# A change to a kernel

A Trainium2 kernel in raw Bass. Each change is traced through the code before it is run; then its result is given, and at the end why.

## The inputs

From the reference program:

~~~python
D_MODEL = 1024
BATCH = 1
SEQ = 1024
DEPTH = 1
N_META = 16
GLA_WIDTH = D_MODEL // 2
GLA_HEADS = 4
GLA_DV = GLA_WIDTH // GLA_HEADS
GLA_DK = GLA_DV // 2
GLA_QK = GLA_HEADS * GLA_DK
GATE_RANK = 16
GATE_NORM = 16.0
CHUNK = 64
SUB = 16
CONV_CH = D_MODEL - GLA_WIDTH
CONV_K = 3
D_FF = 4 * D_MODEL
EPS = 1e-6
PROJ_SIZES = (GLA_QK, GLA_QK, GLA_WIDTH, GLA_WIDTH, GATE_RANK, CONV_CH, CONV_CH, CONV_CH)
PROJ_WIDTH = 2 * GLA_QK + 2 * GLA_WIDTH + GATE_RANK + 3 * CONV_CH
_first_inputs = first_inputs
_narrow_inputs = first_inputs
HEAD_DIM = 64
W_FOX = (D_MODEL * 3 // 8) // HEAD_DIM * HEAD_DIM
N_HEADS_FOX = W_FOX // HEAD_DIM
CONV_CH_2 = D_MODEL // 4
W_DIL = D_MODEL - W_FOX - CONV_CH_2
N_HEADS_DIL = W_DIL // HEAD_DIM
DILATION_PAIRS = ((128, 1), (512, 4), (2048, 16))
CONV_K_2 = 31
FFN_CONV_K = 3
D_FF_2 = ((8 * D_MODEL // 3 + 127) // 128) * 128
Q_BLOCK = 128
OFF_QA = 0
OFF_KA = OFF_QA + W_FOX
OFF_VA = OFF_KA + W_FOX
OFF_FA = OFF_VA + W_FOX
def setup_inputs(seed=0):
    out = dict(first_inputs(seed))
    for name, value in second_inputs(seed + 1).items():
        if name != "x":
            out[name + "_2"] = value
    for name, value in third_inputs(seed + 2).items():
        if name != "x":
            out[name + "_3"] = value
    return out
def setup_inputs(seed=0):
    import zlib
    import numpy as np
    out = dict(_drawn_inputs(seed))
    spreads = {}
    factors = {'norm1_pre_3': 3.638, 'norm1_post_3': 3.91, 'b_pool_3': 3.636}
    for name, (base, spread) in spreads.items():
        noise = np.random.default_rng([zlib.crc32(name.encode()), seed]).standard_normal(out[name].shape)
        drawn = base * np.exp(spread * noise) if base else spread * noise
        out[name] = jnp.asarray(drawn.astype(out[name].dtype))
    for name, factor in factors.items():
        out[name] = (out[name] * factor).astype(out[name].dtype)
    return out
~~~

## The kernel

This version passes the check below. Parts that the changes do not touch are left out, as marked.

~~~python
from contextlib import ExitStack
import numpy as np
import concourse.bass as bass
from concourse import mybir
F = mybir.dt.float32
R = mybir.dt.float32r
BF = mybir.dt.bfloat16
U8 = mybir.dt.uint8
ALU = mybir.AluOpType
ACT = mybir.ActivationFunctionType
AX = mybir.AxisListType
MUL, ADD, SUB, MAX, MIN = ALU.mult, ALU.add, ALU.subtract, ALU.max, ALU.min
P = 128
S = 1024
# ... lines 15 to 21 left out
DN = {"up": "dn", "fa1_": "fa2_", "fup": "fdn"}
UP = {dn: t for t, dn in DN.items()}
NQ = {"up": 16, "fa1_": 16, "fup": 22}
ORD = {"up": 2, "fa1_": 3, "fup": 2}
SZ = {"up": [8, 4, 4, 8, 8], "fa1_": [8, 4, 4, 8, 8], "fup": [8, 8, 6]}
FST = {t: [sum(z[:g]) for g in range(len(z))] for t, z in SZ.items()}
# ... lines 28 to 37 stand in the diff
NEG = -1e30
W2 = 6
COLS = {}
def _columns():
    at = 0
# ... lines 43 to 53 left out
        self.sem, self.step, self.n, self.at = sem, step, 0, {}
    def inc(self, *names):
        self.n += self.step
        for name in names:
            assert self.at.get(name, self.n) == self.n, name
            self.at[name] = self.n
        return self.sem, self.step
# ... lines 61 to 67 left out
    def wait_ge(self, sem, value):
        if value > self.passed.get(sem.name, 0):
            self.passed[sem.name] = value
            self.e.wait_ge(sem, value)
# ... lines 72 to 80 left out
def v3(ap, n):
    return ap.rearrange("p (a b) -> p a b", a=n)
def half(hf):
    return slice(512 * hf, 512 * hf + 512)
def blk(c):
    return slice(P * c, P * c + P)
def stream(d):
# ... lines 88 to 96 left out
        plan(f"cb{m}", d["w_in"][12 + m])
    def phases(up, dn, t):
# ... lines 99 to 104 stand in the diff
        plan(f"wo{m}", d["w_out"][m])
    phases("w_up", "w_down", "up")
# ... lines 107 to 140 left out
def sub(ap, li):
    w, lo = (2 * LEVELS[li], LEVELS[li]) if li < 7 else (2, li - 7)
# ... lines 143 to 173 left out
def build(nc, d, out):
    ctx = ExitStack()
    with ctx:
# ... lines 177 to 179 left out
        XO, HO = base, base + 32768
        GO = HO + 65536
        WO = GO + 65536
        RO = WO + 24576
        TO = RO + 4096
        CO = TO + 12288
        def at(name, off, shape, dt=F):
            return nc.alloc_sbuf_tensor_at(name, list(shape), dt, offset=off)
# ... lines 188 to 194 left out
        def unit(name, region, n, shape, dt=F):
            return at(name, region + 4096 * n, shape, dt)
        X = at("X", XO, [P, 8, S])
        HH, HL = at("HH", HO, [P, 8, S], R), at("HL", HO + 32768, [P, 8, S], R)
        GH, GL = at("GH", GO, [P, 8, S], R), at("GL", GO + 32768, [P, 8, S], R)
# ... lines 200 to 203 left out
        T = [at(f"T{i}", TO + 4096 * i, [P, S]) for i in range(3)]
        ps = [ctx.enter_context(nc.psum_tensor(f"ps{i}", [P, 1024], F)) for i in range(3)]
        misc = ctx.enter_context(nc.psum_tensor("ps3", [P, 1024], F))
# ... lines 207 to 240 left out
        Q, K, B = (unit(n, GO, i, [P, 2, S]) for n, i in (("Q", 0), ("K", 2), ("B", 4)))
        V, D, AT = unit("V", GO, 6, [P, 8, 512]), unit("D", GO, 10, [P, 2, S]), unit("AT", GO, 12, [P, 4, S])
        XL = [unit("XL0", XO, 0, [P, 2, S]), unit("XL1", XO, 2, [P, 2, S])]
# ... lines 244 to 309 left out
        widx = {name: i for i, (name, ap, sp_) in enumerate(wl)}
# ... lines 311 to 317 left out
        HXF, HF, GF = unit("HXF", HO, 0, [P, 8, S]), unit("HF", HO, 8, [P, 8, S]), unit("GF", GO, 8, [P, 8, S])
        OAT = {"p4": GO, "p7": GO + 16384, "p5": GO + 32768, "p6": GO + 49152}
        OH = {p: at(f"OH{p}", OAT[p], [P, 4, 512], R) for p in OAT}
        OL = {p: at(f"OL{p}", OAT[p] + 8192, [P, 4, 512], R) for p in OAT}
        OF = {p: at(f"OF{p}", OAT[p] + 8192, [P, 4, 512]) for p in OAT}
        AR = [T[1], RT, T[2]]
# ... lines 324 to 330 stand in the diff
            if name == "fa2_4_7":
                return HL[:, 0, :]
            if name in SPLIT:
# ... lines 334 to 343 left out
        def part(t, n, p):
            a, b = pair_of(t, n)
            if p in ("p5", "p6", "p3"):
                i = ("p5", "p6", "p3").index(p) + 3 * (n % 2)
                return (HXF[:, i, half(1)], HH[:, i, half(1)]) if i < 4 else (HF[:, i - 4, half(1)], HL[:, i - 4, half(1)])
            name, h = {"p1": (a, 0), "p2": (a, 1), "p7": (b, 0), "p4": (b, 1)}[p]
            return raw_of(name)[:, half(h)], wlo_of(name)[:, half(h)]
# ... lines 351 to 356 stand in the diff
            k, h = {"p1": (k, 0), "p2": (k + 4, 0), "p3": (k + 4, 1)}[p]
            return HH[:, k, half(h)], HL[:, k, half(h)]
        WAS = {t: [x for x in (tile_name(t, f) for f in range(2 * ORD[t])) if x in ridx][-2:] for t in DN}
        def corners(t, n):
            xz, yw = ps[slot[t + " xz"]], ps[slot[t + " yw"]]
            return xz[:, half(0)], xz[:, half(1)], yw[:, half(0)], yw[:, half(1)]
# ... lines 363 to 375 stand in the diff
            return dma["h0" if ORD[t] == 2 else "h2"](f"{t}h 28" if ORD[t] == 2 else f"{t}h 30")
        def spilled(t, f):
            return dma[f"h{f % 4}"](f"{t}h {f}")
# ... lines 379 to 383 left out
        def following(t, n):
            return widx["{}{}_{}".format(DN[t], *divmod(n + 1, 8))]
# ... lines 386 to 388 left out
        slot = {}
# ... lines 390 to 420 left out
        def freed(g):
            for c in (dv, ac):
                if "free " + g in c.at:
                    return c("free " + g)
            return dv("free " + g)
# ... lines 426 to 448 left out
        def tensor(e):
# ... lines 450 to 452 left out
            held = [None] * 3
            turn = [0]
# ... lines 455 to 470 left out
            def weights(name, nk, m=P):
                lo = [wlo_of(name)[:, m * k:m * k + m] for k in range(nk)]
# ... lines 473 to 475 left out
            def begin(name, hi, lo, toks, nk, k0=0, m=P, ks=None, between=None):
                whi_, wlo_ = weights(name, nk, m)
                o_ = take(name)
# ... lines 479 to 511 left out
            def halves(names, hi, lo, toks, nk, k0=0, between=None, along=False):
                parts = []
                for hf in range(2):
                    order = [(n, k) for k in range(4) for n in (0, 1)] + [(2, k) for k in range(4)] if along and hf == 0 else []
                    order += [(n, k) for k in range(len(order) // 3, nk) for n in range(len(names))] if along else [(n, k) for n in range(len(names)) for k in range(nk)]
                    for n, k in order:
# ... lines 518 to 520 left out
                        o_, whi_, wlo_ = parts[n]
# ... lines 522 to 530 left out
            def fast(t, n):
                bx, bz, by, bw = corners(t, n)
                bank = {"p1": bx, "p2": bx, "p5": bz, "p3": bz, "p6": by, "p7": by, "p4": bw}
                for j, p in enumerate(PARTS):
                    q.wait_ge(*po(f"{t}lo {n} {p}"))
# ... lines 536 to 541 left out
                    elif n > ORD[t]:
                        q.wait_ge(*ac(f"fupc11a {n - 1}") if (t, p) == ("fup", "p1") else dv({"p1": f"{t}c11 {n - 1}", "p5": f"{t}c12a {n - 1}", "p6": f"{t}u3 {n - 1}", "p4": f"{t}c21a {n - 1}"}[p]))
                    wh, wl_ = wh_of(t, 7 * (n - ORD[t]) + j), part(t, n, p)[1]
                    for k in range(4):
                        if n == ORD[t] and p in OAT:
                            q.wait_ge(*either(f"{t}o{p[1]}l {k}"))
                        hi, lo = operand(p, k)
                        e.matmul(bank[p], wh[:, blk(k)], hi, start=k == 0 and p not in ("p2", "p7", "p3"), stop=False, skip_group_check=True)
                        e.matmul(bank[p], wh[:, blk(k)], lo, start=False, stop=False, skip_group_check=True)
                        i = e.matmul(bank[p], wl_[:, blk(k)], hi, start=False, stop=k == 3, skip_group_check=True)
# ... lines 552 to 563 stand in the diff
            def sums_half(n, hf, at_, *tok):
                for t in tok:
# ... lines 566 to 616 left out
            def spread(g, r, tok):
                o_ = take(g)
# ... lines 619 to 628 left out
            def turn8(g, src, *tok):
                o_ = take(g)
# ... lines 631 to 641 left out
            def h1(k):
# ... lines 643 to 649 left out
            for m in range(2):
                o_ = take(f"z{m}")
# ... lines 652 to 662 left out
            def fills(name):
                for x in FILL.get(name, ()):
                    a = x[1] if len(x) > 1 else 0
                    if x[0] == "pair":
                        t_ = x[2]
                        g = f"at{a}{t_}"
                        o_ = take(g)
# ... lines 670 to 679 left out
                    elif x[0] == "meta":
                        o_ = take("kdm")
# ... lines 682 to 687 left out
                    elif x[0] == "kv":
                        o_ = take(f"kv{a}")
# ... lines 690 to 701 left out
                    elif x[0] == "front":
                        o_ = take(f"o{a}")
# ... lines 704 to 715 left out
                    elif x[0] == "back":
                        o_ = take(f"oT{a}")
# ... lines 718 to 1022 left out
            def pool_out(m):
                o_ = take(f"yb{m}")
# ... lines 1025 to 1035 left out
            def spatial(m):
                o_ = take(f"sp{m}")
# ... lines 1038 to 1077 left out
                    spread_half("nf", 0, misc, dv("nf r1 h0"))
            job("fa1_3", hhs, hls, lambda k: [], 8, between=lambda k: k == 2 and spread_half("nx", 1, misc, dv("nx r1 h1")))
# ... lines 1080 to 1086 stand in the diff
            for n_, (t_, tok) in enumerate(((T[2], dv("nf acc5 h1")), (T[1], ac("nf sq6 h1")), (T[0], ac("nf sq7 h1")))):
                q.wait_ge(*tok)
# ... lines 1089 to 1092 left out
        def scalar(e):
# ... lines 1094 to 1097 left out
            def highs(upto):
                while todo and widx[todo[0]] <= upto:
                    name = todo.pop(0)
                    q.wait_ge(*dma[f"w{widx[name] % 4}"](name))
                    t = UP.get(name.split("0_")[0])
                    if name == "fa1_0":
                        q.wait_ge(*dv("zu3"))
# ... lines 1105 to 1111 stand in the diff
                        q.wait_ge(*pe(f"{t}{NQ[t] - 1} p3"))
                    elif ridx[name] >= 2:
                        q.wait_ge(*pe(ring[ridx[name] - 2]))
                    e.activation(whi_of(name), v3(raw_of(name), 2) if name in SPLIT else raw_of(name), ACT.Copy).then_inc(*ac.inc("hi " + name))
# ... lines 1116 to 1164 left out
            def high(n, x, dst, *tok, scale=1.0):
                for t in tok:
                    q.wait_ge(*t)
                e.activation(dst, x, ACT.Copy, scale=scale).then_inc(*ac.inc(n))
# ... lines 1169 to 1177 left out
            def fast_hi(t, w):
                n, p = w // 7 + ORD[t], PARTS[w % 7]
                a, b = pair_of(t, n)
                if p in ("p1", "p2"):
                    q.wait_ge(*dma[f"w{widx[a] % 4}"](a))
                elif p == "p4":
                    q.wait_ge(*dma[f"w{widx[b] % 4}"](b))
                else:
                    q.wait_ge(*either(f"{t}s{p[1]} {n}"))
                if w > 3:
                    q.wait_ge(*pe(f"{t}{(w - 4) // 7 + ORD[t]} {PARTS[(w - 4) % 7]}"))
                else:
                    q.wait_ge(*pe(WAS[t][w // 2]))
                e.activation(wh_of(t, w), part(t, n, p)[0], ACT.Copy).then_inc(*ac.inc(f"{t}hi {n} {p}"))
            def fast_s(t, n):
                q.wait_ge(*pe(f"{t}{n} p1"))
                if t != "fup":
                    q.wait_ge(*spilled(t, earlier(t, n, 1)))
                elif n == ORD[t]:
                    q.wait_ge(*dv("cv1b"))
                elif n == ORD[t] + 1:
                    q.wait_ge(*spilled(t, 1))
                else:
                    q.wait_ge(*dv(f"fupcvb {n - 2}"))
                e.activation(hidden(t, n)[1][:, 1, :], corners(t, n)[0], ACT.Copy).then_inc(*ac.inc(f"{t}s {n}"))
# ... lines 1203 to 1208 left out
                    q.wait_ge(*ac.now())
                e.activation(x, x, ACT.Square).then_inc(*ac.inc(f"{t}sq {f}"))
# ... lines 1211 to 1216 stand in the diff
                m = ORD[t]
                for n in range(m, 16):
                    for j in range(7):
# ... lines 1220 to 1222 left out
                            fast_square(t, n - 1, 1, bias)
                        elif j == 1:
# ... lines 1225 to 1240 stand in the diff
                q.wait_ge(*dv(f"fupc21 {n}" if hf else f"fupc12 {n}"))
                q.wait_ge(*dv(f"fupc22 {n}" if hf else f"fupc11 {n}"))
# ... lines 1243 to 1246 left out
                e.activation(v3(o[:], 2), x, ACT.Identity, scale=col("ffn_w", 3 * f + 2), bias=col("ffn_b", f)).then_inc(*ac.inc(f"fupci{hf} {n}"))
            def conv_out(n):
                q.wait_ge(*dv(f"fupcvb {n}"))
                e.activation(TX, v3(ps[slot["fup cv"]][:], 2), ACT.Copy).then_inc(*ac.inc(f"fupbo {n}"))
# ... lines 1251 to 1336 left out
            def fills(name, only=None):
                for x in FILL.get(name, ()):
# ... lines 1339 to 1353 left out
                    elif x[0] == "front":
                        o_ = ps[slot[f"o{a}"]]
# ... lines 1356 to 1685 left out
            def mixed(m, hf=None):
                h = slice(0, S) if hf is None else half(hf)
                tag = "" if hf is None else f" h{hf}"
                o_ = ps[slot[f"wo3{m}"]][:, h]
# ... lines 1690 to 1745 left out
            def on_last7(m):
                square("nf", m, X[:, m, :], dv(f"fa2_ x4 {m}"), *([spilled("fa1_", f) for f in (28, 29, 30, 31)] if m == 0 else []))
                e.activation(X[:, m, :], X[:, m, :], ACT.Copy, scale=gains[:, 24 + m:25 + m]).then_inc(*ac.inc(f"xg {m}"))
# ... lines 1749 to 1777 left out
            for w in (2, 3):
                fast_hi("fa1_", w)
# ... lines 1780 to 1795 stand in the diff
                    q.wait_ge(*dv(f"fa2_ x4 {m} h{hf}"))
                    q.wait_ge(*dv(f"nf acc{m - 2}" if m < 7 else f"nf acc5 h{hf}"))
                    e.activation(T[(m - 1) % 2][:, h], X[:, m, h], ACT.Square).then_inc(*ac.inc(f"nf sq{m} h{hf}"))
                    e.activation(X[:, m, h], X[:, m, h], ACT.Copy, scale=gains[:, 24 + m:25 + m]).then_inc(*ac.inc(f"xg {m} h{hf}"))
                root_half("nf", hf, 512)
        def vector(e):
            q = Waits(e)
            def tt(o, a, b, op, *names):
                e.tensor_tensor(o, a, b, op).then_inc(*dv.inc(*names))
# ... lines 1805 to 1808 left out
            def by_rt(g, dst, *names):
                q.wait_ge(*pe(g))
                e.tensor_tensor(dst, ps[slot[g]][:], RT[:], MUL).then_inc(*dv.inc("free " + g, *names))
            def low(n, x, g, hi, dst):
                q.wait_ge(*ac(n.replace("hl", "hh")))
                e.scalar_tensor_tensor(out=dst, in0=x, scalar=g, in1=hi.bitcast(F), op0=MUL, op1=SUB).then_inc(*dv.inc(n))
# ... lines 1815 to 1899 left out
            def level(li):
                hsz = LEVELS[li]
                nb = S // (2 * hsz)
                bv, dv_, qv, kv, xv = (t[:].rearrange("p t (n w) -> p (t n) w", w=2 * hsz) for t in (B, D, Q, K, XL[li % 2]))
# ... lines 1904 to 2008 left out
            def to_x(name, m, *names):
                q.wait_ge(*pe(name))
                tt(X[:, m, :], ps[slot[name]][:], X[:, m, :], ADD, "free " + name, *names)
# ... lines 2012 to 2061 left out
            def fast_step(t, n, p, bias):
# ... lines 2063 to 2065 left out
                if p == "p6":
                    q.wait_ge(*ac(f"{t}s {n}"))
                    if n > ORD[t]:
                        q.wait_ge(*spilled(t, earlier(t, n, 0)))
# ... lines 2070 to 2084 left out
                    q.wait_ge(*dv.now())
                    finish(ha[:, 1, :], ha[:, 1, :], 1, bias, f"{t}c12 {n}")
# ... lines 2087 to 2106 stand in the diff
                to_x(f"wo{m}", m, f"x2 {m}")
                if m:
# ... lines 2109 to 2117 left out
            def row_step(n):
                for k in range(8):
                    for f in ADAS[n]:
                        w_, part_ = AR[f % 3][:, blk(k)], misc[:, 512 + P * (f % 4):640 + P * (f % 4)]
                        if k == 0:
                            q.wait_ge(*dma[f"ar{f % 3}"](f"ada{f}"))
                            q.wait_ge(*(dv(f"red ada{f - 4}") if f > 3 else ac("n2 rt")))
                            e.tensor_scalar(part_, w_, SC[:, 0:1], None, MUL).then_inc(*dv.inc(f"row{f} 0"))
# ... lines 2126 to 2471 left out
            def row2_step(n):
                for k in range(8):
                    for f in BROWS[n]:
                        w_, part_ = AR2[f % 4][:, blk(k)], misc[:, 512 + P * (f % 4):640 + P * (f % 4)]
# ... lines 2476 to 2551 left out
            for m in range(4):
# ... lines 2553 to 2565 left out
                for j in range(m + 1):
                    s_ = 1 << j
                    o_ = (a_, b_)[j % 2]
# ... lines 2569 to 2679 left out
            q.wait_ge(*pe("wo37"))
            operands1("fa1_")
# ... lines 2682 to 2689 stand in the diff
                    stt(OF["p6"][:, i, :], X[:, i + 4, half(1)], fc_gain(i + 4), OF["p5"][:, i, :], MUL, SUB, f"fa1_o6f {i}")
                    return
# ... lines 2692 to 2694 left out
            def fresh_low(p, i):
                q.wait_ge(*dv({"p5": f"fa1_o6f {i}", "p6": f"fa1_o7f {i}", "p4": f"fa1_o4f {i}", "p7": f"fa1_o7f {i}"}[p]))
# ... lines 2697 to 2702 left out
            q.wait_ge(*ac("nx rt"))
            for f in (1, 0, 2):
                drain("fa1_", f, True)
# ... lines 2706 to 2710 left out
            drain("fa1_", 3, True)
# ... lines 2712 to 2714 left out
            drain("fa1_", 4, True)
            for i in range(4):
# ... lines 2717 to 2728 stand in the diff
                name = f"fa2_4_{m}"
                q.wait_ge(*pe(name if hf else name + " h0"))
                q.wait_ge(*dv(f"fa2_ x3 {m}"))
# ... lines 2732 to 2762 left out
        def gpsimd(e):
# ... lines 2764 to 2767 left out
            def lows(upto):
                while todo and widx[todo[0]] <= upto:
                    name = todo.pop(0)
                    if name in LOW_V:
                        continue
                    q.wait_ge(*ac("hi " + name))
                    if name in SPLIT:
                        e.tensor_tensor(v3(wlo_of(name), 2), v3(raw_of(name), 2), whi_of(name).bitcast(F), SUB).then_inc(*po.inc("lo " + name))
                        continue
                    e.tensor_tensor(wlo_of(name), raw_of(name), whi_of(name).bitcast(F), SUB).then_inc(*po.inc("lo " + name))
            def behind(name):
                lows(widx[name] + 2)
            def tt(o, a, b, op, *names):
                e.tensor_tensor(o, a, b, op).then_inc(*po.inc(*names))
# ... lines 2782 to 2786 left out
            def low(n, x, hi, dst, tok):
                q.wait_ge(*tok)
                tt(dst, x, hi.bitcast(F), SUB, n)
# ... lines 2790 to 2821 left out
            def row_tile(name, vec, *tok):
                w_ = raw_of(name).rearrange("p (k m) -> p k m", k=8)
                q.wait_ge(*dma[f"w{widx[name] % 4}"](name))
# ... lines 2825 to 2827 left out
            def fast_lo(t, w):
                n, p = w // 7 + ORD[t], PARTS[w % 7]
                x, o = part(t, n, p)
                q.wait_ge(*ac(f"{t}hi {n} {p}"))
                if p in ("p1", "p4", "p5"):
                    q.wait_ge(*either(f"{t}s6 {n}"))
# ... lines 2834 to 2845 stand in the diff
                if n < LAST[t]:
                    lows(following(t, max(1, n)))
# ... lines 2848 to 2917 left out
            lows(widx[tile_name("fup", 2 * ORD["fup"] - 1)])
# ... lines 2919 to 2933 left out
            low("y3l1", UU[:, 1, :], HH[:, 1, :], HL[:, 1, :], ac("y3h1"))
            behind("zu3")
# ... lines 2936 to 2942 stand in the diff
                for k in (0, 1, 3, 4, 6):
# ... lines 2944 to 2946 left out
        def sync(e):
            q = Waits(e)
            w_todo = list(range(len(wl)))
            def load(sem_name, o, i, name):
                e.dma_start(o, i).then_inc(*dma[sem_name].inc(name))
            def loads(upto):
# ... lines 2953 to 2958 stand in the diff
                    dst = raw_of(name)
                    if len(ap.shape) == 3:
                        dst = dst.rearrange("p (k m) -> p k m", k=ap.shape[1])
                    load(f"w{j % 4}", dst, ap, name)
# ... lines 2963 to 2983 left out
            def gates(c):
                if c > 1:
                    q.wait_ge(*po(f"yl c{c - 2}"))
# ... lines 2987 to 2991 left out
            for m in range(4):
                for n in ("cc", "cx", "cb"):
# ... lines 2994 to 3000 left out
                    elif m == 3 and n == "cx":
                        q.wait_ge(*po("yl c7"))
# ... lines 3003 to 3011 left out
                if m < 3:
                    q.wait_ge(*dv(f"yc{m}"))
# ... lines 3014 to 3028 left out
            def reload(t, f, k, up, *tok):
                for x in tok:
# ... lines 3031 to 3036 stand in the diff
                    if t == "fup" and f == 3:
                        spill(t, 0, v3(T[CT[0][1]][:], 2), dv("fups0"))
                    behind(tile_name(t, f))
                    if f and t != "fup":
                        spill(t, f - 1, v3(T[(f - 1) % 3][:], 2), at_of(f"{t}s{f - 1}"))
                if t == "fup":
# ... lines 3043 to 3062 stand in the diff
                    spill(t, z, hidden(t, z)[0], dv(f"fups{z}"))
# ... lines 3064 to 3073 left out
            def row_load(f):
                q.wait_ge(*dv("red ada%d" % (f - 3) if f > 2 else "upc12 15"))
                if f in (0, 2):
                    q.wait_ge(*dma["h1" if f == 0 else "h2"]("uph 29" if f == 0 else "uph 30"))
                load(f"ar{f % 3}", AR[f % 3][:], d["w_ada"][f], f"ada{f}")
            fast_all("up")
            for n in range(40):
                if n > 32:
                    q.wait_ge(*dv(f"dn x4 {n - 33}"))
# ... lines 3083 to 3133 left out
            def row2_load(f):
# ... lines 3135 to 3139 left out
                else:
                    q.wait_ge(*(spilled("fup", late) if f % 4 in (1, 2) else dv(f"fupcvb {late}")))
# ... lines 3142 to 3162 left out
                behind(f"wo3{m}")
            for k in range(8):
# ... lines 3165 to 3174 stand in the diff
            for hf in range(2):
                for k in range(8):
# ... lines 3177 to 3179 left out
        (pe, ac, dv, po), dma = counts(Draft)
# ... lines 3181 to 3183 left out
        (pe, ac, dv, po), dma = counts(Count)
# ... lines 3185 to 3190 left out
        def _(e):
            sync(e)
        @block.scalar
        def _(e):
            scalar(e)
        @block.vector
        def _(e):
            vector(e)
        @block.gpsimd
        def _(e):
            gpsimd(e)
        @block.tensor
        def _(e):
# ... lines 3204 to 3309 left out
~~~

## The check

Each version is built for the chip and then run in the instruction-level simulator with its race detector on. The run must end, and the outputs must be finite and agree with the reference within bounds. A version can fail by a data race, a semaphore race, a deadlock, NaN or inf, wrong values, a read of memory that it has not written, or a refusal by the build. The simulator fills memory that was never written with NaN and refuses most reads of bytes that still belong to an earlier tile. The race detector takes semaphore waits and drains, with what follows from them, as order. Queue order serves between TensorE's matmuls and transposes, except in the row-tile case below; on another engine it does not order a compute instruction's write after an earlier compute instruction's read, whatever the distance. It also counts as data races, when nothing orders them, two engines on one PSUM bank and 32-partition quadrant, reads included; two matmuls from different row tiles of one tiling mode into one bank and quadrant; and two Pool instructions in which different Q7 cores both read or both write the same 16 partitions, the cores being counted from each operand's start partition. A wait on an engine's compute instruction covers its earlier compute instructions. Most reads of SBUF or PSUM bytes last written under another tensor's name are refused, padding included.

## Change 1, to the kernel above

~~~diff
--- before.py
+++ after.py
@@ -28,10 +28,24 @@
 LAST = {t: 8 * len(SZ[t]) - 1 for t in SZ}
 BROWS = [[4]] + [[3 * n + 2, 3 * n + 3, 3 * n + 4] for n in range(1, 14)] + [[]] * 10
 assert sum(BROWS, []) == list(range(4, 44))
+BLOCKS = (((1, 0), (1, 1), 1, (0, 0), None, 0, ((1, 0, 1), (1, 1, -1))),
+          ((1, 1), None, 0, (1, 0), (0, 0), -1, ((0, 0, 1), (1, 0, 1))),
+          ((0, 0), (0, 1), 1, (1, 1), None, 0, ((0, 0, -1), (0, 1, 1))),
+          ((0, 1), (1, 1), -1, (1, 0), (1, 1), 1, ((0, 0, 1),)),
+          ((0, 0), (1, 1), 1, (0, 0), (1, 1), 1, ((0, 0, 1), (1, 1, 1))),
+          ((1, 0), (0, 0), -1, (0, 0), (0, 1), 1, ((1, 1, 1),)),
+          ((0, 0), None, 0, (0, 1), (1, 1), -1, ((0, 1, 1), (1, 1, 1))))
+NK = 12
+NSTEP = len(BLOCKS) * NK
+BORDER = ([(k, j) for a in (0, 2) for k in (0, 1) for j in (a, a + 1)] + [(k, j) for k in range(2, NK - 2) for j in range(4)]
+          + [(k, j) for a in (0, 2) for k in (NK - 2, NK - 1) for j in (a, a + 1)])
+WPLACE = [v % 4 for v in range(NSTEP // 2 - 2)] + [1, 2]
+def writers(i, h):
+    return [b for b in range(len(BLOCKS)) if (i, h) in [o[:2] for o in BLOCKS[b][6]]]
 def tile_name(t, f):
     return f"fup{'ab'[f % 2]}{f // 2}" if t == "fup" else f"{t}{f}"
 FAST = {tile_name(t, f) for t in DN for f in range(2 * ORD[t], 2 * NQ[t])}
-SPLIT = ("dn0_0", "fa2_0_0", "fdn0_0")
+SPLIT = ("dn0_0", "fdn0_0")
 LOW_V = ("fa1_1", "fa1_2", "fa1_3")
 EARLY = ("qa1", "qa2", "ka0", "ka1")
 LEVELS = (64, 32, 16, 8, 4, 2, 1)
@@ -99,6 +113,8 @@
         for f in range(2 * NQ[t]):
             plan(tile_name(t, f), d[up][NQ[t] * (f % 2) + f // 2 if t == "fup" else f])
         for g, z in enumerate(SZ[t]):
+            if t == "fa1_" and g < 4:
+                continue
             for m in range(8):
                 plan(f"{DN[t]}{g}_{m}", d[dn][m, :, FST[t][g] * P:(FST[t][g] + z) * P])
     for m in range(8):
@@ -324,7 +340,15 @@
         TB = [HF[:, 2:4, half(1)], v3(T[1][:], 2), v3(T[2][:], 2), v3(T[0][:], 2)]
         TB2 = [v3(x[:], 2) for x in (RT, T[2], T[1], T[0])]
         AR2 = [T[2], RT, T[1], T[0]]
+        TB3 = [HF[:, 2:4, half(1)], v3(T[0][:], 2), v3(T[1][:], 2), v3(T[2][:], 2)]
         TX = TB[0]
+        GXF = unit("GXF", GO, 0, [P, 8, S])
+        BU = {(0, 0): [GF[:, k // 2, half(k % 2)] for k in range(NK)], (1, 0): [GXF[:, k // 2, half(k % 2)] for k in range(NK)],
+              (1, 1): [HXF[:, k, half(1)] for k in range(4, 8)] + [HF[:, k, half(1)] for k in (4, 5, 6, 7, 0, 1, 2, 3)],
+              (0, 1): [HXF[:, k, half(0)] for k in range(4, 8)] + [HF[:, k, half(0)] for k in range(4, 8)] + [HXF[:, k, half(1)] for k in range(4)]}
+        wplace = (WO, TO + 4096, WO + 8192, RO)
+        WF = [at(f"WF{i}", a, [P, 2048]) for i, a in enumerate(wplace)]
+        WR = [at(f"WR{i}", a, [P, 2048], R) for i, a in enumerate(wplace)]
         hsc = nc.dram_tensor("hsc", (32, P, S), F, kind="Internal").ap()
         def whi_of(name):
             n = int(np.prod(wl[widx[name]][1].shape[1:]))
@@ -351,6 +375,23 @@
         def wh_of(t, w):
             return at_whi[(ridx[WAS[t][0]] + w % 4 // 2) % 2][w % 2]
         at_whi = [[whi[i][:, half(h)] for h in range(2)] for i in range(2)]
+        def wblock(s, x, rounded=False):
+            v, k = divmod(s, 2)
+            return (WR if rounded else WF)[WPLACE[v]][:].rearrange("p (x j k m) -> p x j k m", x=2, j=4, k=2)[:, x, :, k, :]
+        def bring(s):
+            return HH[:, s % 4, half(0)], HL[:, s % 4, half(0)]
+        def bbank(b, j):
+            n = (4 * b + j) % 6
+            return ps[slot[f"S{n // 2}"]][:, half(n % 2)]
+        def btoken(b, j, i, h):
+            name = f"S+ {b} {j} {i}{h}"
+            return ac(name) if name in ac.at else dv(name)
+        def bload_of(l, h, k):
+            return dma[f"hr{k}"](f"S{l}{h} {k}")
+        def wload_of(s):
+            return dma[f"sg{WPLACE[s // 2]}"](f"SW {s // 2}")
+        def gf_sem(k):
+            return f"yc{k}" if k < 4 else f"yl{k - 4}"
         def operand(p, k):
             if p in OAT:
                 return OH[p][:, k, :], OL[p][:, k, :]
@@ -363,13 +404,13 @@
         def rowt(f):
             return (adat2 if f // 2 % 2 else adat)[:, f % 2, :]
         def hidden(t, n):
-            b, i = TB2 if t == "fup" else TB, (n - ORD[t]) % 2
+            b, i = {"fup": TB2, "fa1_": TB3, "up": TB}[t], (n - ORD[t]) % 2
             return b[2 * i], b[2 * i + 1]
         def earlier(t, n, hf):
             m = ORD[t]
             if n > m + 1:
                 return 2 * n - 4 + hf
-            return None if (n, hf) == (m, 0) else max(f for f in range(2 * m) if f % 3 == {(m, 1): 1, (m + 1, 0): 2, (m + 1, 1): 0}[n, hf])
+            return None if (n, hf) == (m, 0) else max(f for f in range(2 * m) if f % 3 == ({(m, 1): 1, (m + 1, 0): 2, (m + 1, 1): 0} if t == "up" else {(m, 1): 0, (m + 1, 0): 1, (m + 1, 1): 2})[n, hf])
         def last_tx(t):
             if t == "fup":
                 return dv("fups21")
@@ -552,12 +593,38 @@
                     freed_ = {"p2": pair_of(t, n)[:1], "p7": pair_of(t, n)[1:]}.get(p, ())
                     i.then_inc(*pe.inc(f"{t}{n} {p}", *freed_))
             def fast_all(t):
-                for g in (" yw", " xz") if t == "fup" else (" xz", " yw"):
+                for g in (" xz", " yw") if t == "up" else (" yw", " xz"):
                     take(t + g)
                 for n in range(ORD[t], NQ[t]):
                     fast(t, n)
                     if (t, n) == ("fup", ORD[t]):
                         take("fup cv")
+            def blocks(t):
+                slot["S1"], slot["S2"] = slot[t + " yw"], slot[t + " xz"]
+                slot["S0"] = 3 - slot["S1"] - slot["S2"]
+                q.wait_ge(*freed(held[slot["S0"]]))
+                for b, (wx, wy, ws, bu, bv, bs, outs) in enumerate(BLOCKS):
+                    for k, j in BORDER:
+                        s = NK * b + k
+                        o_, n = bbank(b, j), 4 * b + j
+                        if k == 0:
+                            if n > 5:
+                                for i, h, sg in BLOCKS[(n - 6) // 4][6]:
+                                    q.wait_ge(*btoken(*divmod(n - 6, 4), i, h))
+                            elif n > 1:
+                                q.wait_ge(*freed(t + (" yw" if n < 4 else " xz")))
+                        q.wait_ge(*dv(f"S lT {s}"))
+                        q.wait_ge(*po(f"S lW {s}"))
+                        (hi, lo), wh, wl_ = bring(s), wblock(s, 1, True)[:, j, :], wblock(s, 0, True)[:, j, :]
+                        e.matmul(o_, wh, hi, start=k == 0, stop=False, skip_group_check=True)
+                        e.matmul(o_, wh, lo, start=False, stop=False, skip_group_check=True)
+                        i_ = e.matmul(o_, wl_, hi, start=False, stop=k == NK - 1, skip_group_check=True)
+                        done_ = ([f"S {s}"] if j == 3 else []) + ([f"SM {b} {j // 2}"] if k == NK - 1 and j % 2 else [])
+                        if done_:
+                            i_.then_inc(*pe.inc(*done_))
+                for n in range(3):
+                    held[slot[f"S{n}"]] = f"S{n}"
+                turn[0] = slot["S2"]
             def down(t, n):
                 g, j = divmod(n, 8)
                 job(f"{DN[t]}{g}_{j}", hhs if g % 2 else ghs, hls if g % 2 else gls, lambda k: [either(f"{DN[t]}l {FST[t][g] + k}")], SZ[t][g])
@@ -1080,7 +1147,8 @@
             for f in range(4, 2 * ORD["fa1_"]):
                 job(f"fa1_{f}", hhs, hls, lambda k: [], 8)
             fast_all("fa1_")
-            for n in range(37):
+            blocks("fa1_")
+            for n in range(32, 37):
                 down("fa1_", n)
             halves(["fa2_4_5", "fa2_4_6", "fa2_4_7"], ghs, gls, lambda k, hf: [either(f"fa2_l {24 + k}")], 8, between=tail)
             q.wait_ge(*ac("nf sd h0"))
@@ -1105,7 +1173,9 @@
                     elif name in ("wo37", "fa1_3"):
                         q.wait_ge(*pe("sp3"))
                     elif name == "fa2_4_7":
-                        q.wait_ge(*pe("fa2_3_7"))
+                        q.wait_ge(*pe(f"S {NSTEP - 1}"))
+                    elif name in ("fa2_4_0", "fa2_4_1"):
+                        q.wait_ge(*pe("fa1_15 p3"))
                     elif name in SPLIT:
                         q.wait_ge(*pe(f"{t}{NQ[t] - 2} p6"))
                     elif t and name[-3:] in ("0_1", "0_2"):
@@ -1211,6 +1281,39 @@
             def high_down(t, f, k, up):
                 x, o = (HF, HH) if up else (GF, GH)
                 high(f"{DN[t]}h {f}", x[:, k, :], o[:, k, :], dma[f"hr{k if up else 8 + k}"](f"{t}hr {f}"))
+            def block_copy(s):
+                b, k = divmod(s, NK)
+                x = BLOCKS[b][4] or BLOCKS[b][3]
+                q.wait_ge(*bload_of(*x, k))
+                q.wait_ge(*(dv(f"S lT {s - 2}") if s > 1 else ac("nx rt")))
+                e.activation(misc[:, half(s % 2)], BU[x][k], ACT.Copy).then_inc(*ac.inc(f"S cp {s}"))
+            def block_highs(s):
+                b, k = divmod(s, NK)
+                wx, wy, ws, bu, bv, bs, outs = BLOCKS[b]
+                if bv:
+                    q.wait_ge(*dv(f"S sT {s}"))
+                q.wait_ge(*pe(f"S {s - 4}" if s > 3 else "fa1_15 p1"))
+                e.activation(bring(s)[0], misc[:, half(s % 2)] if bv else BU[bu][k], ACT.Copy).then_inc(*ac.inc(f"S hT {s}"))
+                q.wait_ge(*(po(f"S sW {s}") if wy else wload_of(s)))
+                e.activation(wblock(s, 1, True), wblock(s, 0), ACT.Copy).then_inc(*ac.inc(f"S hW {s}"))
+            def block_out(b, part_):
+                for i, h, sg in BLOCKS[b][6]:
+                    if b == writers(i, h)[0] and sg > 0:
+                        for j in (2 * part_, 2 * part_ + 1):
+                            q.wait_ge(*pe(f"SM {b} {part_}"))
+                            q.wait_ge(*dma[f"x{4 * i + j}"]("spill2"))
+                            e.activation(X[:, 4 * i + j, half(h)], bbank(b, j), ACT.Copy).then_inc(*ac.inc(f"S+ {b} {j} {i}{h}"))
+            def block_step(s):
+                if s + 1 < NSTEP:
+                    block_copy(s + 1)
+                block_highs(s)
+                if s > NK and s % NK in (2, 3):
+                    block_out(s // NK - 1, s % NK - 2)
+                if s > 65 and s % 2 == 0 and s < 82:
+                    k = (s - 66) // 2
+                    high(f"fa2_h {24 + k}", GF[:, k, :], GH[:, k, :], dma[gf_sem(k)](f"fa1_hr {24 + k}"), dv(f"S sT {4 * NK - 1}"))
+                if s == 81:
+                    highs(widx["fa2_4_0"])
             def fast_all(t, bias=None):
                 for w in range(0 if t == "up" else 4, 4):
                     fast_hi(t, w)
@@ -1225,16 +1328,23 @@
                             fast_s(t, n)
                             if n > m:
                                 fast_square(t, n - 1, 0, bias)
-                        if (n, j) == (15, 1):
+                        if t == "fa1_":
+                            if (n, j) == (15, 3):
+                                block_copy(0)
+                            elif n == 15 and j > 3:
+                                block_step(j - 4)
+                        elif (n, j) == (15, 1):
                             highs(following(t, -1))
                         elif (n, j) == (15, 4):
                             for k in range(8):
                                 q.wait_ge(*pe(f"{t}15 p4" if k < 4 else f"{t}15 p7"))
                                 high_down(t, k, k, 0)
-                highs(following(t, 0))
+                if t == "up":
+                    highs(following(t, 0))
                 fast_square(t, 15, 1, bias)
                 fast_square(t, 15, 0, bias)
-                highs(following(t, 1))
+                if t == "up":
+                    highs(following(t, 1))
             def conv_in(n, hf):
                 x, f = hidden("fup", n)[hf], NPAIR * hf + n
                 o = ps[slot["fup cv"]]
@@ -1780,16 +1890,12 @@
             relu(5)
             fa1_square(5)
             fast_all("fa1_", bias7)
-            for n in range(40):
-                g, j = divmod(n, 8)
+            for s in range(3, NSTEP):
+                block_step(s)
+            for n in range(32, 40):
                 down("fa1_", n)
-                if g == 0:
-                    q.wait_ge(*pe(f"fa2_0_{j}"))
-                    q.wait_ge(*dma[f"x{j}"]("spill2"))
-                    q.wait_ge(*dv("nx acc7 h1"))
-                    e.activation(X[:, j, :], ps[slot[f"fa2_0_{j}"]][:], ACT.Copy).then_inc(*ac.inc(f"fa2_ x0 {j}", f"free fa2_0_{j}"))
-                elif g == 4 and 0 < j < 6:
-                    on_last7(j - 1)
+                if 32 < n < 38:
+                    on_last7(n - 33)
             for hf in range(2):
                 h = half(hf)
                 for m in (5, 6, 7):
@@ -2087,20 +2193,66 @@
             def low_down(t, k):
                 q.wait_ge(*ac(f"{DN[t]}h {k}"))
                 tt(GL[:, k, :], GF[:, k, :], GH[:, k, :].bitcast(F), SUB, f"{DN[t]}l {k}")
+            def block_sum(s):
+                b, k = divmod(s, NK)
+                wx, wy, ws, bu, bv, bs, outs = BLOCKS[b]
+                if bv:
+                    q.wait_ge(*ac(f"S cp {s}"))
+                    q.wait_ge(*bload_of(*bu, k))
+                    tt(misc[:, half(s % 2)], BU[bu][k], misc[:, half(s % 2)], ADD if bs > 0 else SUB, f"S sT {s}")
+            def block_low(s):
+                hi, lo = bring(s)
+                q.wait_ge(*pe(f"S {s - 4}" if s > 3 else "fa1_15 p1"))
+                q.wait_ge(*ac(f"S cp {s}"))
+                q.wait_ge(*ac(f"S hT {s}"))
+                tt(lo, misc[:, half(s % 2)], hi.bitcast(F), SUB, f"S lT {s}")
+            def block_out(b, part_):
+                q.wait_ge(*pe(f"SM {b} {part_}"))
+                for j in (2 * part_, 2 * part_ + 1):
+                    for i, h, sg in BLOCKS[b][6]:
+                        x, w = X[:, 4 * i + j, half(h)], writers(i, h)
+                        names = [f"S+ {b} {j} {i}{h}"]
+                        if (b, i, h) in ((6, 0, 1), (6, 1, 1)):
+                            names.append(f"fa2_ x3 {4 * i + j}")
+                        if j in (1, 3) and (b, i, h) == (6, 1, 1):
+                            names.append(f"free S{j // 2}")
+                        elif (b, j) == (5, 3):
+                            names.append("free S2")
+                        if b > w[0]:
+                            q.wait_ge(*btoken(w[w.index(b) - 1], j, i, h))
+                            tt(x, x, bbank(b, j), ADD if sg > 0 else SUB, *names)
+                        elif sg < 0:
+                            q.wait_ge(*dma[f"x{4 * i + j}"]("spill2"))
+                            e.tensor_scalar(x, bbank(b, j), -1.0, None, MUL).then_inc(*dv.inc(*names))
+            def block_step(s):
+                if s < NSTEP:
+                    block_sum(s)
+                if s:
+                    block_low(s - 1)
+                if s > NK and s % NK in (3, 4):
+                    block_out(s // NK - 1, s % NK - 3)
+                if s > 69 and s % 4 == 2:
+                    k = (s - 70) // 4 * 2 + 1
+                    q.wait_ge(*ac(f"fa2_h {24 + k}"))
+                    tt(GL[:, k, :], GF[:, k, :], GH[:, k, :].bitcast(F), SUB, f"fa2_l {24 + k}")
             def fast_all(t, bias=False):
                 for n in range(ORD[t], 16):
                     if n < 15:
                         fast_sums(t, n + 1)
                     fast_step(t, n, "p6", bias)
                     fast_step(t, n, "p7", bias)
-                    if n == 15:
+                    if n == 15 and t == "up":
                         low_down(t, 1)
                     fast_step(t, n, "p2", bias)
-                    if n == 15:
+                    if n == 15 and t == "up":
                         low_down(t, 3)
                         low_down(t, 5)
                         low_down(t, 7)
+                    elif n == 15:
+                        block_step(1)
                     fast_step(t, n, "p4", bias)
+                    if n == 15 and t == "fa1_":
+                        block_step(2)
                     fast_step(t, n, "p3", bias)
             for m in range(8):
                 q.wait_ge(*dma[f"x{m}"]("load2"))
@@ -2682,8 +2834,6 @@
             factors_half("nx", 1)
             def on_last7(m):
                 square_sum("nf", m)
-            def first_copy_x(j):
-                return ac(f"fa2_ x0 {j}")
             def fresh(p, i):
                 if p == "p6":
                     q.wait_ge(*ac(f"fa1_o5f {i}"))
@@ -2717,12 +2867,15 @@
                 fresh_low("p7", i)
             drain("fa1_", 5, True)
             fast_all("fa1_", True)
-            for n in range(8, 40):
-                g, j = divmod(n, 8)
-                q.wait_ge(*(dv(f"fa2_ x{g - 1} {j}") if g > 1 else first_copy_x(j)))
-                if n < 37:
-                    to_x(f"fa2_{g}_{j}", j, f"fa2_ x{g} {j}")
-                if g == 4 and 0 < j < 6:
+            for s in range(3, NSTEP + 1):
+                block_step(s)
+            block_out(6, 0)
+            block_out(6, 1)
+            for j in range(8):
+                q.wait_ge(*dv(f"fa2_ x3 {j}"))
+                if j < 5:
+                    to_x(f"fa2_4_{j}", j, f"fa2_ x4 {j}")
+                if 0 < j < 6:
                     on_last7(j - 1)
             def last_x(m, hf):
                 h = half(hf)
@@ -2834,12 +2987,33 @@
                 elif p in ("p2", "p6"):
                     q.wait_ge(*either(f"{t}s3 {n}"))
                 e.tensor_tensor(o, x, wh_of(t, w).bitcast(F), SUB).then_inc(*po.inc(f"{t}lo {n} {p}"))
+            def block_sum(s):
+                wx, wy, ws = BLOCKS[s // NK][:3]
+                if wy:
+                    q.wait_ge(*wload_of(s))
+                    tt(wblock(s, 0), wblock(s, 0), wblock(s, 1), ADD if ws > 0 else SUB, f"S sW {s}")
+            def block_step(s):
+                if s + 1 < NSTEP:
+                    block_sum(s + 1)
+                q.wait_ge(*ac(f"S hW {s}"))
+                tt(wblock(s, 0, True), wblock(s, 0), wblock(s, 1, True).bitcast(F), SUB, f"S lW {s}")
+                if s in (72, 74, 77, 80):
+                    k = 2 * (72, 74, 77, 80).index(s)
+                    low(f"fa2_l {24 + k}", GF[:, k, :], GH[:, k, :], GL[:, k, :], ac(f"fa2_h {24 + k}"))
+                elif s == 82:
+                    lows(widx["fa2_4_0"])
             def fast_all(t):
                 m = 7 * (NQ[t] - ORD[t])
                 for w in range(m):
-                    if w == m - 3:
+                    if w == m - 3 and t != "fa1_":
                         lows(following(t, -1))
+                    elif w == m - 2 and t == "fa1_":
+                        block_sum(0)
                     fast_lo(t, w)
+                if t == "fa1_":
+                    for s in range(NSTEP):
+                        block_step(s)
+                    return
                 for k in (0, 2, 4, 6):
                     low(f"{DN[t]}l {k}", GF[:, k, :], GH[:, k, :], GL[:, k, :], ac(f"{DN[t]}h {k}"))
             def down(t, n):
@@ -2936,7 +3110,7 @@
             lows(widx["fa1_0"])
             lows(widx[pair_of("fa1_", ORD["fa1_"] - 1)[1]])
             fast_all("fa1_")
-            for n in range(40):
+            for n in range(32, 40):
                 down("fa1_", n)
             for hf in range(2):
                 h = half(hf)
@@ -2953,6 +3127,8 @@
                 while w_todo and w_todo[0] <= upto:
                     j = w_todo.pop(0)
                     name, ap, sp_ = wl[j]
+                    if name in ("fa2_4_0", "fa2_4_1", "fa2_4_2", "fa2_4_3"):
+                        q.wait_ge(*pe("S 73" if name < "fa2_4_2" else f"S {NSTEP - 1}"))
                     if j >= 4:
                         n0, _, sp0 = wl[j - 4]
                         q.wait_ge(*(pe(n0) if sp0 else dv("red " + n0)))
@@ -3031,6 +3207,49 @@
                     q.wait_ge(*x)
                 q.wait_ge(*dma[f"h{f % 4}"](f"{t}h {f}"))
                 load(f"hr{k if up else 8 + k}", (HF if up else GF)[:, k, :], hsc[f], f"{t}hr {f}")
+            def weight_load(v):
+                before = [u for u in range(v) if WPLACE[u] == WPLACE[v]]
+                if before:
+                    q.wait_ge(*pe(f"S {2 * before[-1] + 1}"))
+                elif v == 1:
+                    q.wait_ge(*spilled("fa1_", 28))
+                    q.wait_ge(*spilled("fa1_", 29))
+                elif v == 3:
+                    q.wait_ge(*spilled("fa1_", 31))
+                    q.wait_ge(*dv("fa1_c12 15"))
+                else:
+                    q.wait_ge(*pe("fa1_28" if v == 0 else "fa1_30"))
+                    q.wait_ge(*pe("fa1_29" if v == 0 else "fa1_31"))
+                b, k = divmod(2 * v, NK)
+                for x in BLOCKS[b][:2]:
+                    if x:
+                        y, (i, l) = BLOCKS[b][:2].index(x), x
+                        f = k + NK * l
+                        load(f"sg{WPLACE[v]}", WF[WPLACE[v]][:, 1024 * y:1024 * y + 1024].rearrange("p (j c) -> p j c", j=4),
+                             d["w_fc2"][4 * i:4 * i + 4, :, f * P:(f + 2) * P].rearrange("j p c -> p j c"), f"SW {v}" if y or not BLOCKS[b][1] else f"SW {v} x")
+            def block_load(l, h, k, *tok):
+                for x in tok:
+                    q.wait_ge(*x)
+                f = k + NK * l
+                q.wait_ge(*spilled("fa1_", f))
+                load(f"hr{k}", BU[l, h][k], hsc[f][:, half(h)], f"S{l}{h} {k}")
+            def blocks():
+                for v in range(3, NSTEP // 2):
+                    if v == 41:
+                        loads(widx["fa2_4_1"])
+                    weight_load(v)
+                    for k in (2 * (v - 3) % NK, 2 * (v - 3) % NK + 1):
+                        if v < 9:
+                            block_load(1, 0, k, pe("fa1_15 p7"), ac(f"S cp {k}"))
+                        elif v < 15:
+                            block_load(1, 1, k, pe("fa1_15 p3"), dv(f"S sT {NK + k}"), *([spilled("fa1_", 30)] if k > 9 else []))
+                        elif 26 < v < 33:
+                            block_load(0, 1, k, ac(f"S cp {2 * NK + k}"))
+                    if 31 < v < 40:
+                        k = v - 32
+                        q.wait_ge(*dv(f"S sT {5 * NK + min(2 * k + 1, NK - 1)}"))
+                        q.wait_ge(*spilled("fa1_", 24 + k))
+                        load(gf_sem(k), GF[:, k, :], hsc[24 + k], f"fa1_hr {24 + k}")
             def fast_all(t):
                 m, z = 2 * ORD[t], NQ[t] - 1
                 for f in range(m):
@@ -3043,20 +3262,29 @@
                     spill(t, 1, v3(T[CT[1][1]][:], 2), dv("fups1"))
                 else:
                     spill(t, m - 1, v3(T[(m - 1) % 3][:], 2), at_of(f"{t}s{m - 1}"))
+                limit = widx["fa1_31" if t == "fa1_" else f"{DN[t]}0_3"]
                 for n in range(ORD[t], z + 1):
-                    loads(min(widx[tile_name(t, 0)] + 2 * n + 4, widx[f"{DN[t]}0_3"]))
-                    loads(min(widx[tile_name(t, 0)] + 2 * n + 5, widx[f"{DN[t]}0_3"]))
+                    loads(min(widx[tile_name(t, 0)] + 2 * n + 4, limit))
+                    loads(min(widx[tile_name(t, 0)] + 2 * n + 5, limit))
+                    if (t, n) == ("fa1_", z):
+                        weight_load(0)
+                        for k in range(4):
+                            block_load(0, 0, k, pe("fa1_15 p5"))
+                        weight_load(1)
+                        for k in range(4, NK):
+                            block_load(0, 0, k, pe("fa1_15 p5" if k < 8 else "fa1_15 p6"))
+                        weight_load(2)
                     if t == "fup":
                         if n > ORD[t]:
                             spill(t, n - 1, hidden(t, n - 1)[0], dv(f"fups{n - 1}"))
                     else:
                         spill(t, 2 * n + 1, hidden(t, n)[1], ac(f"{t}sq {2 * n + 1}"))
-                    if n == z - 1:
+                    if n == z - 1 and t != "fa1_":
                         for k in range(4):
                             reload(t, k, k, 0, pe(f"{t}{z} p5"))
                     if t != "fup":
                         spill(t, 2 * n, hidden(t, n)[0], ac(f"{t}sq {2 * n}"))
-                    if n == z - 1:
+                    if n == z - 1 and t != "fa1_":
                         for k in range(4, 8):
                             reload(t, k, k, 0, pe(f"{t}{z} p6"))
                 if t == "fup":
@@ -3165,10 +3393,11 @@
                 q.wait_ge(*at_x6(k))
                 load(f"x{k}", xsc[:, k, :], X[:, k, :], "spill2")
             fast_all("fa1_")
-            for n in range(40):
+            blocks()
+            for n in range(32, 40):
                 down("fa1_", n)
                 if n == 33:
-                    q.wait_ge(*pe("fa2_3_7"))
+                    q.wait_ge(*pe(f"S {NSTEP - 1}"))
                     for k in range(8):
                         q.wait_ge(*dma[f"x{k}"]("spill2"))
                         load(f"xr{k}", XR[:, k, :], xsc[:, k, :], f"xr{k}")
~~~

### Trace

1. The hunks, in order.
- Constants: `BLOCKS` (seven products), `NK = 12`, `NSTEP = 84`, `BORDER`, `WPLACE`, `writers`; `fa2_0_0` leaves `SPLIT`.
- `phases`: tiles `fa2_0..3` leave the weight list.
- Buffers: `TB3`, `GXF`, `BU`, and `WF`/`WR` (8192 bytes each at `WO`, `TO+4096`, `WO+8192`, `RO`).
- Helpers: `wblock`, `bring` (ring of 4 in `HH`/`HL` half 0), `bbank` (six banks of `ps`), `btoken`; semaphores `hr`, `sg`, `yc`, `yl`.
- `hidden` and `earlier` remapped for `fa1_`.
- Tensor: new take order, `blocks`, `down` from 32.
- Scalar: `highs` waits, `block_copy`, `block_highs`, `block_out`, `block_step` (uses `misc`); the old copy to `X` goes.
- Vector: `block_sum`, `block_low`, `block_out`, `block_step`; `first_copy_x` goes.
- GpSimd: `block_sum`, `block_step`.
- Sync: `weight_load`, `block_load`, `blocks`, `limit`, waits on `S 73` and `S 83`.

2. Does the algebra hold? With weights A(i,l) and hidden B(l,h):
- b0 is (A10+A11)B00, to +C10 and −C11.
- b1 is A11(B10−B00), to C00 and C10.
- b2 is (A00+A01)B11, to −C00 and +C01.
- b3 is (A01−A11)(B10+B11), to C00.
- b4 is (A00+A11)(B00+B11), to C00 and C11.
- b5 is (A10−A00)(B00+B01), to C11.
- b6 is A00(B01−B11), to C01 and C11.

These are the seven Strassen products. The dropped groups hold 8+4+4+8 = 24 = 2·`NK` chunks, and group 4 keeps f = 24..31. The sums are right.

3. Operands and names. `tt(misc, BU, misc, ...)` has one PSUM input and an fp32 output. GpSimd touches only `WF`, `WR`, `GF`, `GH`, `GL`, all in SBUF. The DMA writes `WF`; `S sW` and `S hW` read `WF`; `S hW` and `S lW` write `WR`, which the matmuls read. Where `wy` is None, the x=1 half is written by `S hW` before its first read. Each `BU` slice is loaded and read under one name. The creation of `sg0..3` is in lines left out.

4. Are the new places free when loaded?
- `WF1` covers `T[1]`, `T[2]`. For n=14, (14−3)%2 = 1, so `TB3` puts f=28 and 29 there, and `weight_load(1)` waits `spilled` 28 and 29.
- `WF3` covers `RO` and `T[0]`; n=15 puts f=31 in `T[0]`, and v=3 waits `spilled("fa1_", 31)`.
- `BU[0,0]` k<8 is `GO+32768..+49152`, the p5 operands, behind `fa1_15 p5`; k≥8 lies in the p6 area, behind `p6`.
- `BU[1,1]` k=10,11 is `HF[:, 2:4, half(1)]`, which holds f=30; the line `if k > 9` adds that wait.
- The `GF` reload waits `S sT 60+min(2k+1,11)`, the last read of `BU[0,0]`. The `GH` write waits `S sT 47`, the last read of `BU[1,0]`.
- `loads(widx["fa2_4_1"])` waits `S 73`, the end of v=36, the last user of place 0.

Every one of these has its wait printed.

5. The `misc` banks. `S cp s` writes half s%2 after `S lT s-2`. `S sT s` waits `S cp s`; `S hT s` waits `S sT s` when it reads `misc`; `S lT s` waits both scalar tokens. Scalar and vector take turns on each bank. Earlier users of `misc` before `nx rt` are in lines left out.

6. Semaphores `hr{k}`. The load of (1,0,k) waits `S cp k`, which waited for (0,0,k). The load of (1,1,k) waits `S sT 12+k`, which waited for (1,0,k). The load of (0,1,k) waits `S cp 24+k`, which waited for (1,1,k). One transfer is in flight per semaphore. On `sg`, `SW v` names the total of both transfers, and the next load waits for the matmuls that used them. No wait can be met by a wrong increment.

7. Is there a cycle? The tightest point is b=1, j=2: n=6 waits for the tokens of (0,0), before `S 12` is raised. Scalar emits its token in step 14, which needs `S 10`, `S lT 13`, `S sT 14`. Vector emits its token in step 15, which needs `S 10` and `S hT 14`. None needs `S 12`. On sync, v=14 waits `S sT 23`, which needs weights up to v=10 only; v=39 waits `S 71` and feeds scalar step 80. At the end b5 uses n%6 = 2..5 and b6 uses 0..3, matching `free S2`, `free S0`, `free S1`. The printed waits run forward.

8. Who reads `bbank(0, j)`? b0 has outputs `(1, 0, 1)` and `(1, 1, -1)`, and `writers` gives b0 as first writer of both.
- Scalar, positive sign: `e.activation(X[:, 4 * i + j, half(h)], bbank(b, j), ACT.Copy)`.
- Vector, negative sign: `e.tensor_scalar(x, bbank(b, j), -1.0, None, MUL)`.

For j=0, n=0, and both read half 0 of `ps[slot["S0"]]` on all 128 partitions. The Trainium skill, "PSUM — Partial Sum Buffer", states that a ScalarE read and a VectorE read on one bank and quadrant collide, and the check counts such a pair as a data race. Does any wait order the two?

9. Scalar first? Scalar calls `block_out(0, 0)` at `s % NK in (2, 3)`, so s=14. Its step 14 emits `S cp 15`, `S hT 14`, `S hW 14`, then `S+ 0 0 10` and `S+ 0 1 10`. Vector calls `block_out(0, 0)` at `s % NK in (3, 4)`, so s=15. Its waits up to the read are:
- `block_sum(15)`: `S cp 15` and the load of (1,0,3);
- `block_low(14)`: `S 10`, `S cp 14`, `S hT 14`;
- `block_out`: `SM 0 0` and `x4` `spill2`.

The latest scalar token is `S hT 14`, two instructions before the bank read. The `btoken` wait sits under `if b > w[0]`, false here. `SM 0 0` derives from `S lT 11` and `S lW 11` at most. The load of (1,0,3) comes at v=4, behind `S cp 3`. The scalar read is not covered.

10. Vector first? Before its read, scalar waits `S lT 13`, `S sT 14`, `S 10`, `SW 7` (issued behind `S 7` and early tokens), `SM 0 0` and `spill2`. The latest vector token is `S lT 13` from vector step 14, earlier than the `tensor_scalar` of step 15. Neither direction is ordered, so the two reads of the bank are concurrent for the detector.

11. The other trips. Part 1 repeats the gap: scalar step 15 against vector step 16, which sees only `S cp 16` and `S hT 15`. At b=1, scalar copies `bbank(1, 0)` in step 26, and vector adds the same bank in step 27 after `btoken(0, 0, 1, 0)`, a token from step 14. At b=2 scalar copies C01 in step 38 while vector subtracts into C00 in step 39. From b=3 on, vector alone reads.

12. Weighing. The algebra, the buffer reuse, the semaphores and the wait graph close on printed lines. The unordered pair of steps 8 to 10 rests wholly on printed lines and holds on every schedule, since no chain of waits joins the two reads. It is met once product b0 ends, at scalar step 14 and vector step 15, before any output is compared. The forecast is a data race: a PSUM bank conflict between ScalarE and VectorE on `bbank(0, 0)`.

Verdict before the run: it fails with a data race (chance of passing: 5 in 100).

### Result

The version failed with a data race.

~~~text
PsumBankConflict: PSUM bank conflict (core 0): DVE READ(ps1) and the earlier Activation READ(ps1) both use PSUM bank 2, partitions 0-31, and nothing orders them: the earlier instruction is Activation instruction #1499 and engine DVE is only synchronized with Activation instructions through #1497.
Prior Instruction I-4716 : ACT Activation wait:S[d_x4]>=80 out=[dt.float32@X_49_set+4096:[[8192, 128], [1, 512]]] in=[dt.float32@ps1_set:[[1024, 128], [1, 512]], 0, 1, 0] func=ActivationFunctionType.Copy  update:S[act_done]++1
Current Instruction I-10299 : DVE TensorScalarPtr wait:S[d_x4]>=80 out=[dt.float32@X_49_set+4608:[[8192, 128], [1, 512]]] in=[dt.float32@ps1_set:[[1024, 128], [1, 512]], -1] op0=AluOpType.mult reverse0=False op1=AluOpType.bypass reverse1=False apply_transpose=False is_tensor_scalar_addr=False is_scalar_tensor_tensor=False is_tensor_tensor_scan=False negate_second_output=False  update:S[dve_done]++1
~~~

## Trying a fix

Steps 8 to 10 found this. Activation #1499 is `S+ 0 0 10` (X+4096); #1497 is `S hT 14`, DVE's latest scalar token before its negated read of ps1 bank 2 (X+4608). Vector must wait for scalar's same-bank copy; step 11's products b1 and b2 need it too.

~~~diff
--- before.py
+++ after.py
@@ -2211,4 +2211,7 @@
                 for j in (2 * part_, 2 * part_ + 1):
                     for i, h, sg in BLOCKS[b][6]:
+                        if b == writers(i, h)[0] and sg > 0:
+                            q.wait_ge(*ac(f"S+ {b} {j} {i}{h}"))
+                    for i, h, sg in BLOCKS[b][6]:
                         x, w = X[:, 4 * i + j, half(h)], writers(i, h)
                         names = [f"S+ {b} {j} {i}{h}"]
~~~

Every vector read of a bank that scalar also reads now follows scalar's copy, in b0, b1 and b2, both parts. Scalar copies part 0 in step 14, needing vector only through `S lT 13` and `S sT 14`; part 1 in step 15 needs `S lT 14` and `S sT 15`. Vector emits these before the new waits, so no cycle appears. The main risk is a later fault hidden by the first, around `misc`, the final group or lines left out. Chance of passing: 77 in 100.

The patched version passed the check.

The run confirms that, in the simulator, the added wait closes the conflict and makes no deadlock; the patched version was not run on a chip. The patch cures the fault and adds no more order than the shared banks need. It gives up the overlap of the two reads of one bank, and keeps the whole change. Its one loop also mends `b1` and `b2`, for which no run showed a fault of their own.

## Why change 1 failed

The Trainium skill, "PSUM — Partial Sum Buffer", gives the rule that decides the case: two engines may not access one bank and quadrant at once, two reads included. Before the change each `fa2_` result of groups 0 to 3 had one reader: ScalarE copied group 0, and VectorE's `to_x` added groups 1 to 3.

A chip would be harmed whenever the reads overlap. That is plausible, since after `S hT 14` each engine has one instruction to run before its read of the bank, `S hW 14` on ScalarE and `S lT 14` on VectorE: the page reports a collision error and mostly wrong data for colliding readers (not run on a chip).

The trace in hindsight. Steps 8 to 10 decided it, and they hold. One step is false. Step 3 says GpSimd "touches only `WF`, `WR`, `GF`, `GH`, `GL`"; the new `block_step` also calls `lows(widx["fa2_4_0"])` at s = 82, which touches `raw_of`, `whi_of` and `wlo_of` of that tile. The verdict did not depend on it. Step 3 (creation of `sg0..3`) and step 5 (earlier users of `misc`, beyond printed parts such as those of `row_step` and `row2_step`) rested on left-out lines; the patched version's pass closes those doubts, and steps 2, 4, 6 and 7, for the simulator only. The repeats of step 11 are not shown in the message.

To carry over. When a change lets one PSUM bank feed two outputs that ScalarE and VectorE evacuate separately, check that, where they share a quadrant, one read is ordered after the other's completion, by a direct wait or a chain of waits; a shared wait on the matmul does not order the two reads.
